# Weight-combination sums of the seven-product FFN units moved from VectorE to GpSimd, with the semaphores and counts that go with them

A Trainium2 kernel in raw Bass, reviewed for correctness before it was run.

## The reference

~~~python
import math
import jax, jax.numpy as jnp
from jax import lax
import numpy as np
D_MODEL = 1024
BATCH = 1
SEQ = 512
DEPTH = 2
HEAD_DIM = 64
A_GROUPS = ((128, 1), (512, 4), (2048, 16))
A_HEADS_PER_GROUP = 4
A_N_GROUPS = len(A_GROUPS)
A_WIDTH = A_N_GROUPS * A_HEADS_PER_GROUP * HEAD_DIM
A_OUT = A_HEADS_PER_GROUP * HEAD_DIM
BLK = 128
B_CHUNK = 128
B_GROUPS = 4
B_WIDTH = 512
B_GROUP_DIM = B_WIDTH // B_GROUPS
C_WINDOWS = (2, 4, 8, 16)
C_GROUPS = len(C_WINDOWS)
C_WIDTH = 512
C_GROUP_DIM = C_WIDTH // C_GROUPS
N_BRANCH = 3
D_FF = 2816
EPS = 1e-6
Q_OFF = 0
K_OFF = Q_OFF + A_WIDTH
V_OFF = K_OFF + A_WIDTH
UB_OFF = V_OFF + A_WIDTH
VB_OFF = UB_OFF + B_WIDTH
C_OFF = VB_OFF + B_WIDTH
G_OFF = C_OFF + C_WIDTH
IN_WIDTH = G_OFF + N_BRANCH * D_MODEL
kernel_name = "hybrid_dilated_gmlp_pool_macaron"
def rms_norm(x, g):
    xf = x.astype(jnp.float32)
    y = xf * lax.rsqrt(jnp.mean(xf * xf, axis=-1, keepdims=True) + EPS)
    return (y * g.astype(jnp.float32)).astype(x.dtype)
def layer_norm(x, g, b):
    xf = x.astype(jnp.float32)
    mu = jnp.mean(xf, axis=-1, keepdims=True)
    xc = xf - mu
    y = xc * lax.rsqrt(jnp.mean(xc * xc, axis=-1, keepdims=True) + EPS)
    return (y * g.astype(jnp.float32) + b.astype(jnp.float32)).astype(x.dtype)
def swiglu(h, w_gate, w_up, w_down):
    return (jax.nn.silu(h @ w_gate) * (h @ w_up)) @ w_down
def dilated_window_attention(q, k, v, window, dil):
    Bn, S, H, Dh = q.shape
    span = window // dil
    unit = dil * BLK
    S_pad = -(-S // unit) * unit
    L = S_pad // dil
    nb = L // BLK
    def to_strided(t):
        t = jnp.pad(t, ((0, 0), (0, S_pad - S), (0, 0), (0, 0)))
        t = t.reshape(Bn, L, dil, H, Dh).transpose(0, 2, 3, 1, 4)
        return t.reshape(Bn, dil, H, nb, BLK, Dh)
    qs, ks, vs = to_strided(q), to_strided(k), to_strided(v)
    prev = lambda t: jnp.pad(t, ((0, 0), (0, 0), (0, 0), (1, 0), (0, 0), (0, 0)))[:, :, :, :-1]
    kb = jnp.concatenate([prev(ks), ks], axis=4)
    vb = jnp.concatenate([prev(vs), vs], axis=4)
    qi = jnp.arange(BLK)[:, None] + BLK
    kj = jnp.arange(2 * BLK)[None, :]
    dist = qi - kj
    band = (dist >= 0) & (dist <= span)
    blk = jnp.arange(nb)[:, None, None]
    valid = band[None] & ~((blk == 0) & (kj[None] < BLK))
    scale = 1.0 / math.sqrt(Dh)
    s = jnp.einsum('brhnqc,brhnkc->brhnqk', qs, kb,
                   preferred_element_type=jnp.float32) * scale
    s = jnp.where(valid, s, -1e30)
    m = jnp.max(s, axis=-1, keepdims=True)
    p = jnp.exp(s - m)
    l = jnp.sum(p, axis=-1, keepdims=True)
    o = jnp.einsum('brhnqk,brhnkc->brhnqc', p, vb.astype(jnp.float32)) / l
    lse = (m + jnp.log(l))[..., 0]
    o = o.reshape(Bn, dil, H, L, Dh).transpose(0, 3, 1, 2, 4).reshape(Bn, S_pad, H, Dh)[:, :S]
    lse = lse.reshape(Bn, dil, H, L).transpose(0, 3, 1, 2).reshape(Bn, S_pad, H)[:, :S]
    return o, lse
def dilated_attention_mixture(q, k, v):
    outs, lses = [], []
    for g, (window, dil) in enumerate(A_GROUPS):
        o, lse = dilated_window_attention(q[:, :, g], k[:, :, g], v[:, :, g], window, dil)
        outs.append(o)
        lses.append(lse)
    w = jax.nn.softmax(jnp.stack(lses, axis=0), axis=0)
    o = jnp.sum(w[..., None] * jnp.stack(outs, axis=0), axis=0)
    Bn, S = o.shape[:2]
    return o.reshape(Bn, S, A_OUT).astype(q.dtype)
def spatial_gating(u, v, w_s, b_s, ln_g, ln_b):
    v = layer_norm(v, ln_g, ln_b)
    Bn, S, _ = v.shape
    nc = S // B_CHUNK
    vc = v.reshape(Bn, nc, B_CHUNK, B_GROUPS, B_GROUP_DIM)
    causal = jnp.tril(jnp.ones((B_CHUNK, B_CHUNK), dtype=bool))
    w = jnp.where(causal[None], w_s, 0.0).astype(v.dtype)
    mixed = jnp.einsum('gts,bnsgc->bntgc', w, vc) + b_s.T[None, None, :, :, None]
    return u * mixed.reshape(Bn, S, B_WIDTH)
def multiscale_pool(xc, w_c, scale_c):
    Bn, S, _ = xc.shape
    xg = xc.reshape(Bn, S, C_GROUPS, C_GROUP_DIM).astype(jnp.float32)
    cs = jnp.cumsum(xg, axis=1)
    t1 = jnp.arange(1, S + 1, dtype=jnp.float32)
    pooled = []
    for gi, w in enumerate(C_WINDOWS):
        c = cs[:, :, gi]
        shifted = jnp.pad(c, ((0, 0), (w, 0), (0, 0)))[:, :S]
        cnt = jnp.minimum(t1, float(w))[None, :, None]
        pooled.append((c - shifted) / cnt - xg[:, :, gi])
    pooled = jnp.stack(pooled, axis=2)
    y = jnp.einsum('bsgc,gcd->bsgd', pooled, w_c.astype(jnp.float32)) * scale_c.astype(jnp.float32)
    return y.reshape(Bn, S, C_WIDTH).astype(xc.dtype)
def setup_inputs(seed: int = 0) -> dict:
    key = jax.random.key(seed)
    ks = jax.random.split(key, 32)
    f32 = jnp.float32
    nrm = lambda k, shape, fan_in: jax.random.normal(k, shape, f32) * (fan_in ** -0.5)
    gain = lambda k, shape: 1.0 + 0.05 * jax.random.normal(k, shape, f32)
    small = lambda k, shape: 0.01 * jax.random.normal(k, shape, f32)
    L = DEPTH
    return {
        "x": jax.random.normal(ks[0], (BATCH, SEQ, D_MODEL), f32),
        "ffn1_norm": gain(ks[1], (L, D_MODEL)),
        "ffn1_w_gate": nrm(ks[2], (L, D_MODEL, D_FF), D_MODEL),
        "ffn1_w_up": nrm(ks[3], (L, D_MODEL, D_FF), D_MODEL),
        "ffn1_w_down": nrm(ks[4], (L, D_FF, D_MODEL), D_FF),
        "mix_norm": gain(ks[5], (L, D_MODEL)),
        "w_in": nrm(ks[6], (L, D_MODEL, IN_WIDTH), D_MODEL),
        "b_gate": small(ks[7], (L, N_BRANCH * D_MODEL)),
        "b_ln_g": gain(ks[8], (L, B_WIDTH)),
        "b_ln_b": small(ks[9], (L, B_WIDTH)),
        "b_w_s": nrm(ks[10], (L, B_GROUPS, B_CHUNK, B_CHUNK), B_CHUNK),
        "b_b_s": gain(ks[11], (L, B_GROUPS, B_CHUNK)),
        "c_w": nrm(ks[12], (L, C_GROUPS, C_GROUP_DIM, C_GROUP_DIM), C_GROUP_DIM),
        "c_scale": gain(ks[13], (L, C_GROUPS, C_GROUP_DIM)),
        "w_proj_a": nrm(ks[14], (L, A_OUT, D_MODEL), A_OUT),
        "w_proj_b": nrm(ks[15], (L, B_WIDTH, D_MODEL), B_WIDTH),
        "w_proj_c": nrm(ks[16], (L, C_WIDTH, D_MODEL), C_WIDTH),
        "w_out": nrm(ks[17], (L, D_MODEL, D_MODEL), D_MODEL),
        "ffn2_norm": gain(ks[18], (L, D_MODEL)),
        "ffn2_w_gate": nrm(ks[19], (L, D_MODEL, D_FF), D_MODEL),
        "ffn2_w_up": nrm(ks[20], (L, D_MODEL, D_FF), D_MODEL),
        "ffn2_w_down": nrm(ks[21], (L, D_FF, D_MODEL), D_FF),
        "final_norm": gain(ks[22], (D_MODEL,)),
    }
def reference(x, ffn1_norm, ffn1_w_gate, ffn1_w_up, ffn1_w_down, mix_norm, w_in, b_gate,
              b_ln_g, b_ln_b, b_w_s, b_b_s, c_w, c_scale, w_proj_a, w_proj_b, w_proj_c,
              w_out, ffn2_norm, ffn2_w_gate, ffn2_w_up, ffn2_w_down, final_norm):
    Bn, S, D = x.shape
    for i in range(DEPTH):
        x = x + 0.5 * swiglu(rms_norm(x, ffn1_norm[i]), ffn1_w_gate[i], ffn1_w_up[i], ffn1_w_down[i])
        h = rms_norm(x, mix_norm[i])
        z = h @ w_in[i]
        qkv_shape = (Bn, S, A_N_GROUPS, A_HEADS_PER_GROUP, HEAD_DIM)
        q = z[..., Q_OFF:K_OFF].reshape(qkv_shape)
        k = z[..., K_OFF:V_OFF].reshape(qkv_shape)
        v = z[..., V_OFF:UB_OFF].reshape(qkv_shape)
        y_a = dilated_attention_mixture(q, k, v)
        uv = jax.nn.gelu(z[..., UB_OFF:C_OFF], approximate=False)
        y_b = spatial_gating(uv[..., :B_WIDTH], uv[..., B_WIDTH:], b_w_s[i], b_b_s[i],
                             b_ln_g[i], b_ln_b[i])
        y_c = multiscale_pool(z[..., C_OFF:G_OFF], c_w[i], c_scale[i])
        gates = jax.nn.sigmoid(z[..., G_OFF:] + b_gate[i]).reshape(Bn, S, N_BRANCH, D)
        merged = (gates[:, :, 0] * (y_a @ w_proj_a[i])
                  + gates[:, :, 1] * (y_b @ w_proj_b[i])
                  + gates[:, :, 2] * (y_c @ w_proj_c[i]))
        x = x + merged @ w_out[i]
        x = x + 0.5 * swiglu(rms_norm(x, ffn2_norm[i]), ffn2_w_gate[i], ffn2_w_up[i], ffn2_w_down[i])
    return rms_norm(x, final_norm)
_drawn_inputs = setup_inputs
def setup_inputs(seed=0):
    import zlib
    import numpy as np
    out = dict(_drawn_inputs(seed))
    spreads = {}
    factors = {'b_gate': 8.0,
     'b_ln_g': 4.196,
     'b_ln_b': 31.628,
     'b_b_s': 2.793,
     'c_scale': 2.969,
     'ffn2_norm': 3.483}
    for name, (base, spread) in spreads.items():
        noise = np.random.default_rng([zlib.crc32(name.encode()), seed]).standard_normal(out[name].shape)
        drawn = base * np.exp(spread * noise) if base else spread * noise
        out[name] = __import__('jax').numpy.asarray(drawn.astype(out[name].dtype))
    for name, factor in factors.items():
        out[name] = (out[name] * factor).astype(out[name].dtype)
    return out
~~~

## The kernel before

This version passed the check below.

Parts that the change does not touch are left out, as marked.

~~~python
from contextlib import ExitStack, contextmanager
import concourse.bass as bass
from concourse import mybir
F32 = mybir.dt.float32
F32R = mybir.dt.float32r
BF16 = mybir.dt.bfloat16
I32 = mybir.dt.int32
ALU = mybir.AluOpType
ACT = mybir.ActivationFunctionType
P = 128
EPS = 1e-6
HEAD_DIM = 64
HEADS = 4
GROUPS = 3
WINDOW0 = 128
RES = 4
CHUNK = 128
POOL_WINDOWS = (2, 4, 8, 16)
PAD = 16
MASKED = -1e30
UNIT_K = 8
UNIT_N = 256
# ... lines 23 to 46 left out
def trunk(nc, x, ffn1_norm, ffn1_w_gate, ffn1_w_up, ffn1_w_down, mix_norm, w_in, b_gate, b_ln_g,
          b_ln_b, b_w_s, b_b_s, c_w, c_scale, w_proj_a, w_proj_b, w_proj_c, w_out, ffn2_norm,
          ffn2_w_gate, ffn2_w_up, ffn2_w_down, final_norm, out):
    DEPTH, D, FF = ffn1_w_gate.shape
    S = x.shape[1]
    KD = D // P
    KF = FF // P
    FF_UNITS = FF // UNIT_N
    D_PAIRS = D // UNIT_N
    TILES = S // P
    A_OUT = HEADS * HEAD_DIM
    A_WIDTH = GROUPS * A_OUT
    BW = b_ln_g.shape[1]
    KA, KB = A_OUT // P, BW // P
    Q_OFF, K_OFF, V_OFF = 0, A_WIDTH, 2 * A_WIDTH
    UB_OFF = 3 * A_WIDTH
    VB_OFF, C_OFF, G_OFF = UB_OFF + BW, UB_OFF + 2 * BW, UB_OFF + 3 * BW
    ATT = HEADS * RES
    PAIRS = ATT // 2
    NEAR = 3 * P
    HQ = P // 2
    KEYS = NEAR + 2 * P
    QK_UNITS = ((0, 1), (2, 3), (4, 5))
    PART_PAIRS = ((0, 3), (3, 7), (7, 11))
    PART_AT = (0, 10, 22)
    DOWN_K = [(2 * p0, 2 * p1) for p0, p1 in PART_PAIRS]
    HALF = x.shape[1] // 2
    KH = KD // 2
    Q = KH * P
    T1_, T3_, T2_, T4_, B11_, B21_, B22_ = (i * Q for i in range(7))
    A11_, A12_, A22_, S1_, S2_, S3_, S4_ = range(7)
    HI_ORDER = (A11_, A12_, A22_, S1_, S3_, S2_, S4_)
    assert (S, D, TILES, RES, KD) == (4 * P, 8 * P, 4, 4, 8) and len(DOWN_K) == 3
    assert FF % UNIT_N == 0 and D_PAIRS == 4 and BW == 2 * UNIT_N == S
    with ExitStack() as ctx:
# ... lines 82 to 84 left out
        KB_ = 1024
# ... lines 86 to 100 left out
        M = 118 * KB_
# ... lines 102 to 128 left out
        CP = PAD + S
# ... lines 130 to 134 left out
        V_SIDES = (1, 0, 0)
# ... lines 136 to 158 left out
        T_FINAL = DEPTH * KD
        T_MIX = T_FINAL + KD
        T_FFN2 = T_MIX + DEPTH * KD
        T_BGATE = T_FFN2 + DEPTH * KD
        T_CSCALE = T_BGATE + DEPTH * 3 * KD
        N_VEC = T_CSCALE + DEPTH * KB
        GAINS = DEPTH * KD
        assert N_VEC <= P
        psum = [ctx.enter_context(nc.psum_tensor(f"psum{s}", [P, 2 * S], F32)) for s in range(2)]
        side = [ctx.enter_context(nc.psum_tensor(f"side{s}", [P, 2 * S], F32)) for s in range(2)]
        def sem(name):
            return ctx.enter_context(nc.semaphore(name))
# ... lines 171 to 221 left out
        ya_hi_made = sem("ya_hi_made")
        head_made = sem("head_made")
        y_ready = sem("y_ready")
        gate_made = sem("gate_made")
        merged_made = sem("merged_made")
        merged_hi_made = sem("merged_hi_made")
        merged_ready = sem("merged_ready")
        dve_step = sem("dve_step")
        turned = sem("turned")
        out_made = [sem(f"out_made_{e}") for e in ("dve", "act")]
        loaded7 = [sem(f"loaded7_{i}") for i in range(3)]
        t_made = sem("t_made")
        p1_copied = sem("p1_copied")
        part_made = sem("part_made")
        product_done = sem("product_done")
        s_made = sem("s_made")
        s_hi_made = sem("s_hi_made")
        s_ready = sem("s_ready")
        block = ctx.enter_context(nc.Block())
        PHASE = 6 * 2 * 3 * KD
        SCORES_AT = (10, 48, 86, 124, 162, 194, 226, 258)
        TURNS_AT = (38, 76, 114, 152, 185, 217, 249, 281)
        MASK_STEPS = 1 + P // RES + (RES - 1) + 6 * RES
        OUT_DVE = ((0, 0, D // 2), (0, D // 2, D), (2, 0, D), (3, 0, D // 2))
        OUT_ACT = ((1, 0, D // 2), (1, D // 2, D), (3, D // 2, D))
        SUMS_AT = D - P
        OUT_BANKS = (0, 2, 0, 1)
        def index7(n):
            return n - PART_AT[1 if n < PART_AT[2] else 2]
        def buffers7(n, s0):
            i = index7(n)
            return ((raw7, raw[1 - s0], raw[s0])[i % 3], (raw7_lo, raw_lo[1 - s0], raw_lo[s0])[i % 3],
                    t7_sum[s0][i % 3], t7_lo[s0][i % 3], (hi7_0, hi7_1[s0])[i % 2])
        def home_d(d, w):
            return w, w_hi[w] if d else hi_d, w_lo[w]
        def blocks(t):
            return t[:, :].rearrange("p (h k c n) -> p h k c n", h=2, k=KH, c=2)
        def tile7(t, at_col):
            return t[:, at_col:at_col + Q].rearrange("p (k n) -> p k n", n=P)
        def pair(t, d, n=2 * S):
            return t[:, bass.ds(d * (2 * S), n)]
        @block.sync
        def _(sp):
# ... lines 265 to 296 left out
            def load7(src, i):
                dst = load7.dst[i % 3]
                sp.dma_start(dst[:, 0:src.shape[1] * UNIT_N].rearrange("p (k n) -> p k n", n=UNIT_N), src).then_inc(loaded7[i % 3], 16)
            def load_ffn(layer, w_gate, w_up, w_down, opened):
                s0 = 1 - load.slot if opened else load.slot
                g0 = counts["split_made"].now() - opened
                load7.dst = (raw7, raw[1 - s0], raw[s0])
                def split_of(n):
                    sp.wait_ge(split_made, g0 + n + 3)
                def done(n):
                    sp.wait_ge(unit_done, g0 + n + 3)
                free7 = {10: (done, 5), 11: (split_of, 9), 12: (split_of, 8), 13: (done, 10), 14: (done, 11), 15: (done, 12),
                         16: (done, 13), 17: (done, 14), 18: (done, 15), 19: (done, 16), 20: (split_of, 18), 21: (done, 17),
# ... lines 310 to 377 left out
        def _(pool):
            def fill(t, c):
                nc.gpsimd.memset(t, c).then_inc(consts_made, 1)
            fill(ident[:, :], 0.0)
            fill(ones[:, :], 1.0)
            pool.wait_ge(consts_made, 2)
            nc.gpsimd.affine_select(out=ident[:, :], in_=ident[:, :], compare_op=ALU.not_equal, fill=1.0,
                                    base=0, pattern=[[-1, P]], channel_multiplier=1).then_inc(consts_made, 1)
            fill(masks[:, :], 0.0)
            pool.wait_ge(consts_made, 4)
            nc.gpsimd.memset(masks[:, NEAR + P:KEYS], MASKED).then_inc(mask_step, 1)
            n = 1
            for d in range(0, P, RES):
                m2 = masks[:, NEAR + P:KEYS]
                pool.wait_ge(mask_step, n)
                nc.gpsimd.affine_select(out=m2, in_=m2, compare_op=ALU.not_equal, fill=0.0, base=-d,
                                        pattern=[[-1, P]], channel_multiplier=1).then_inc(mask_step, 1)
                n += 1
            pool.wait_ge(mask_step, n)
            for r in range(1, RES):
                nc.gpsimd.tensor_copy(masks[:, r * KEYS + NEAR + P:(r + 1) * KEYS], masks[:, NEAR + P:KEYS]).then_inc(mask_step, 1)
                n += 1
            for r in range(RES):
                near = masks[:, r * KEYS + P:r * KEYS + NEAR]
                for sign, base_ in ((1, r - P), (-1, P + WINDOW0 - r)):
                    nc.gpsimd.affine_select(out=near, in_=near, compare_op=ALU.is_ge, fill=MASKED, base=base_,
                                            pattern=[[-sign, 2 * P]], channel_multiplier=RES * sign).then_inc(mask_step, 1)
                    n += 1
                    pool.wait_ge(mask_step, n)
                ends = masks[:, r * KEYS:r * KEYS + P]
                for sign, base_, fill_ in ((1, r, MASKED), (-1, WINDOW0 - r, MASKED), (-1, 3 * P - 1 - r, 0.0)):
                    nc.gpsimd.affine_select(out=ends, in_=ends, compare_op=ALU.is_ge, fill=fill_, base=base_,
                                            pattern=[[-sign, P]], channel_multiplier=RES * sign).then_inc(mask_step, 1)
                    n += 1
                    pool.wait_ge(mask_step, n)
                m1 = masks[:, r * KEYS + NEAR:r * KEYS + NEAR + P]
                nc.gpsimd.affine_select(out=m1, in_=m1, compare_op=ALU.is_ge, fill=MASKED, base=0,
                                        pattern=[[-1, P]], channel_multiplier=1).then_inc(mask_step, 1)
                n += 1
            assert n == MASK_STEPS
            for layer in range(DEPTH):
                pool.wait_ge(side_evacuated[1], 4 + layer * 4 + (2 * layer + 1) * (PART_PAIRS[2][1] - PART_PAIRS[1][0]))
                nc.gpsimd.affine_select(out=w_sT[:, :], in_=w_sT[:, :], compare_op=ALU.is_ge, fill=0.0, base=0,
                                        pattern=[[0, KB], [1, CHUNK]], channel_multiplier=-1).then_inc(w_sT_made, 1)
        @block.tensor
        def _(pe):
            counts = {k: Count() for k in ("ev0", "ev1", "sv0", "sv1", "h", "acc", "act", "w_sT", "pooled",
                                           "vb", "p", "pT", "head", "y", "merged", "unit7", "s")}
            counts["unit"] = Count(2)
            pe_slot = [0]
            def begin(s):
                pe.wait_ge(evacuated[s], counts[f"ev{s}"].next())
                return psum[s]
            def begin_side(s):
                pe.wait_ge(side_evacuated[s], counts[f"sv{s}"].next())
                return side[s]
            def unit():
# ... lines 435 to 437 left out
                return w_hi[slot], w_lo[slot]
            def columns(dst, w, x_hi, x_lo, ks, first, last, x_k0=0, need=None, pause=None, halves=False):
                whi, wlo = w
                order = [(c, k) for c in range(2) for k in ks]
# ... lines 442 to 479 left out
            def open_ffn():
                o = begin(0)
                columns(o, unit(), h_hi, h_lo, range(KD), True, True, need=need_h).then_inc(unit_done, 1)
            def product(o, col, x, w_h, w_l):
                for k in range(KH):
# ... lines 485 to 488 left out
                return mm
            def unit7(n, s0):
                s = n % 2
                o, o2 = begin(s), begin_side(s)
# ... lines 493 to 495 left out
                def w(at_col):
                    return lambda k: hi[:, at_col + k * P:at_col + (k + 1) * P]
                def t_lo(at_col):
                    return lambda k: t[:, at_col + k * P:at_col + (k + 1) * P]
                def b_lo(h, c):
# ... lines 501 to 504 left out
                pe.wait_ge(part_made, 3 * m + 2)
                product(o, 0, S2_, w(T2_), t_lo(T2_)).then_inc(product_done, 1)
                product(o, 2 * HALF, S3_, w(T3_), t_lo(T3_)).then_inc(product_done, 1)
                product(o, 3 * HALF, S1_, w(T1_), t_lo(T1_)).then_inc(product_done, 1)
                pe.wait_ge(part_made, 3 * m + 3)
                product(o2, 0, A22_, w(T4_), t_lo(T4_)).then_inc(product_done, 1)
                unit()
                product(o2, HALF, S4_, w(B22_), b_lo(1, 1)).then_inc(unit_done, 1)
            def ffn():
                s0 = 1 - pe_slot[0]
                o = begin(1)
                columns(o, unit(), h_hi, h_lo, range(KD), True, True,
                        pause=lambda: norm_sums(False)).then_inc(unit_done, 1)
                for n in range(2, 2 * PART_PAIRS[0][1]):
                    columns(begin(n % 2), unit(), h_hi, h_lo, range(KD), True, True).then_inc(unit_done, 1)
                for b, (p0, p1) in enumerate(PART_PAIRS):
                    if b == 1:
# ... lines 522 to 528 left out
                    for d in range(D_PAIRS):
# ... lines 530 to 534 left out
                        columns(o, (whi, wlo), act_hi, act_lo, ks, True, True, need=need_act if d == 0 else None,
                                halves=b == len(PART_PAIRS) - 1).then_inc(unit_done, 1)
            pe.wait_ge(consts_made, 3)
            def turn_in(d, o):
# ... lines 539 to 569 left out
            for layer in range(DEPTH):
# ... lines 571 to 716 left out
                def project(last_head=False):
                    columns(begin(1), unit(), yb_hi, yb_lo, range(KB), True, True).then_inc(unit_done, 1)
                    if last_head:
                        pe.wait_ge(head_made, counts["head"].now(1))
                    columns(begin(0), unit(), ya_hi, ya_lo, range(KA), True, True).then_inc(unit_done, 1)
                    columns(begin(1), unit(), yc_hi, yc_lo, range(KB), True, True).then_inc(unit_done, 1)
                pe.wait_ge(y_ready, counts["y"].next(2))
                project(True)
                with rounds(pe, D_PAIRS - 1, counts, unit=6, ev0=3, ev1=3):
                    for s in (0, 1, 0):
                        columns(begin(s), unit(), h_hi, h_lo, range(KD), True, True).then_inc(unit_done, 1)
                    project()
                counts["merged"].next(D_PAIRS)
# ... lines 730 to 732 left out
                for s in OUT_BANKS:
                    o = begin(s) if s < 2 else begin_side(0)
                    columns(o, unit(), m_hi, m_lo, range(KD), True, True, need=need_merged).then_inc(unit_done, 1)
                open_ffn()
                ffn()
# ... lines 738 to 756 left out
        def _(act):
# ... lines 758 to 761 left out
            def split(k=UNIT_K, n=UNIT_N, parts=1):
                s = slot[0]
                slot[0] = 1 - s
                act.wait_ge(raw_loaded[s], counts[f"raw{s}"].next(16 * parts))
                act.wait_ge(unit_done, counts["unit"].now(2))
                nc.scalar.activation(w_hi[s][:, 0:k * n], raw[s][:, 0:k * n], ACT.Copy).then_inc(hi_made, 1)
            def taken(s):
# ... lines 769 to 794 left out
                counts["sd0"].next()
                act.wait_ge(side_evacuated[0], counts["se0"].next())
                if cols is not None:
                    nc.scalar.activation(cols, cols, ACT.Sqrt)
                nc.scalar.activation(rstd[:, :], rstd[:, :], ACT.Sqrt).then_inc(std_made, 1)
            def step(k=UNIT_K, n=UNIT_N, parts=1):
                split(k, n, parts)
                counts["unit"].next()
            widths = [k1 - k0 for k0, k1 in DOWN_K]
            def ffn(layer, gain, last):
                g0 = counts["unit"].now()
                s0 = 1 - slot[0] if last else slot[0]
                def sums_hi(made, which):
                    act.wait_ge(s_made, counts["s"].now(made))
                    for q in which:
                        a = slice(q * KH * HALF, (q + 1) * KH * HALF)
                        nc.scalar.activation(s_hi[:, a], s_sum[:, a], ACT.Copy).then_inc(s_hi_made, 1)
                def silu():
                    nc.scalar.activation(gs[:, :], gs[:, :], ACT.Silu).then_inc(silu_made, 1)
                def inner(i):
                    first = i == 0
                    if not (first and not last):
                        split()
                    counts["unit"].next()
                    split(UNIT_K if i < PART_PAIRS[0][1] - 1 else DOWN_K[0][1])
# ... lines 820 to 830 left out
                def done(n):
                    act.wait_ge(unit_done, g0 + n + 3)
                def hi(dst, src):
                    nc.scalar.activation(dst, src, ACT.Copy).then_inc(hi_made, 1)
                def hi_b1(n):
                    w_raw, w_lo_, t, t_lo, w = buffers7(n, s0)
                    i = index7(n) % 3
                    act.wait_ge(loaded7[i], counts[f"l{i}"].next(16))
                    hi(w[:, B11_:B11_ + 2 * Q].rearrange("p (h k n) -> p h k n", h=2, n=P), blocks(w_raw)[:, :, :, 0, :])
                def hi_t123(n):
                    w_raw, w_lo_, t, t_lo, w = buffers7(n, s0)
                    act.wait_ge(t_made, counts["t"].next())
                    hi(w[:, 0:3 * Q], t[:, 0:3 * Q])
                def hi_rest(n):
                    w_raw, w_lo_, t, t_lo, w = buffers7(n, s0)
                    act.wait_ge(t_made, counts["t"].next())
                    hi(w[:, T4_:T4_ + Q], t[:, T4_:T4_ + Q])
                    hi(tile7(w, B22_), blocks(w_raw)[:, 1, :, 1, :])
# ... lines 849 to 853 left out
                def split_d(k, d):
                    r, w, _ = home_d(d, slot[0])
                    slot[0] = 1 - slot[0]
                    if d == 1:
                        act.wait_ge(loaded7[0], counts["l0"].next(16))
                    else:
                        act.wait_ge(raw_loaded[r], counts[f"raw{r}"].next(16))
                    act.wait_ge(unit_done, counts["unit"].now(2))
                    a = slice(0, k * UNIT_N)
                    hi(w[:, a], (raw7 if d == 1 else raw[r])[:, a])
# ... lines 864 to 927 left out
            X_IN = (side[0], side[1], psum[1], side[0])
# ... lines 929 to 963 left out
            for layer in range(DEPTH):
# ... lines 965 to 994 left out
                for u in range(2):
                    step()
                    act.wait_ge(unit_done, counts["unit"].now(2))
                    for t in range(TILES):
                        mm = nc.scalar.activation(vb[:, t * BW + u * UNIT_N:t * BW + (u + 1) * UNIT_N],
# ... lines 1000 to 1103 left out
            act.wait_ge(rstd_made, 1 + 3 * DEPTH)
            for n, (t, c0, c1) in enumerate(OUT_ACT):
                act.wait_ge(turned, D_PAIRS + t + 1)
                nc.scalar.activation(x_out[:, t * D + c0:t * D + c1], (side + psum)[t][:, c0:c1], ACT.Copy,
                                     scale=norm_cols[:, t:t + 1]).then_inc(out_made[1], 1)
                act.wait_ge(out_made[1], n + 1)
                act.dma_start(out[0, t * P:(t + 1) * P, c0:c1], x_out[:, t * D + c0:t * D + c1]).then_inc(stored, 16)
        @block.vector
        def _(dve):
            counts = {k: Count() for k in ("unit", "hi", "step", "h_hi", "sq", "acc", "side0", "side1", "std", "rstd",
                                           "silu", "act_hi", "gelu", "ln_std", "yc_hi", "yb_hi", "exp",
                                           "head", "gate", "merged", "pooled", "y", "half", "scored_b", "unit7",
                                           "l0", "l1", "l2", "s_hi", "t")}
            counts |= {k: Count(1) for k in ("ev0", "ev1", "se0", "se1")}
            slot = [0]
            def side_out(s, ins):
                ins.then_inc(side_evacuated[s], 1)
                return counts[f"se{s}"].next()
            def chain(ins):
                ins.then_inc(dve_step, 1)
                dve.wait_ge(dve_step, counts["step"].next())
            def split(k=UNIT_K, n=UNIT_N):
                s = slot[0]
                slot[0] = 1 - s
                dve.wait_ge(hi_made, counts["hi"].next())
                a = slice(0, k * n)
                nc.vector.tensor_tensor(w_lo[s][:, a], raw[s][:, a], w_hi[s][:, a].bitcast(F32),
                                        ALU.subtract).then_inc(split_made, 1)
            def step(k=UNIT_K, n=UNIT_N):
                split(k, n)
                done()
            def done():
                dve.wait_ge(unit_done, counts["unit"].next() + 2)
            def evac(s, ins):
                ins.then_inc(evacuated[s], 1)
# ... lines 1139 to 1148 left out
            def last_residual(scale, d, s):
                if d == D_PAIRS - 1:
                    for c in range(2):
# ... lines 1152 to 1157 left out
                        if c == 0:
                            i_.then_inc(x_half, 1)
                    dve.wait_ge(evacuated[s], evac(s, i_))
                    for c in range(2):
                        dve.wait_ge(sq_made, counts["sq"].next())
                        dve.wait_ge(acc_ready, counts["acc"].now())
                        nc.vector.tensor_tensor(acc[:, :], acc[:, :], us[:, c * S:(c + 1) * S], ALU.add).then_inc(acc_ready, 1)
                        counts["acc"].next()
                else:
                    take(scale, d, s)
                    add_squares(us)
                for c in range(2):
                    x_ = xT[:, (2 * d + c) * S:(2 * d + c + 1) * S]
                    i_ = nc.vector.tensor_scalar(x_, x_, table[:, T_FINAL + 2 * d + c:T_FINAL + 2 * d + c + 1], None, ALU.mult)
                i_.then_inc(h_ready, 1)
            def take(scale, d, s):
                x_, src = pair(xT, d), (psum + side)[s][:, :]
# ... lines 1175 to 1184 left out
            def input_lo(gain, d):
                dve.wait_ge(h_hi_made, counts["h_hi"].next())
                for c in range(2):
                    a = bass.ds(d * (2 * S) + c * S, S)
                    i_ = nc.vector.scalar_tensor_tensor(h_lo[:, a], xT[:, a], table[:, bass.ds(gain + 2 * d + c, 1)],
                                                        h_hi[:, a].bitcast(F32), ALU.mult, ALU.subtract)
                i_.then_inc(h_ready, 1)
            def add_squares(sq):
                dve.wait_ge(sq_made, counts["sq"].next())
                for c in range(2):
                    dve.wait_ge(acc_ready, counts["acc"].now())
                    nc.vector.tensor_tensor(acc[:, :], acc[:, :], sq[:, c * S:(c + 1) * S], ALU.add).then_inc(acc_ready, 1)
                    counts["acc"].next()
            def clear_acc():
# ... lines 1199 to 1201 left out
                dve.wait_ge(side_done[0], counts["side0"].next())
                if by_token:
                    nc.vector.tensor_scalar(norm_cols, side[0][:, S:S + TILES], 1.0 / D, EPS, ALU.mult, ALU.add)
                side_out(0, nc.vector.tensor_scalar(rstd[:, :], side[0][:, 0:S], 1.0 / D, EPS, ALU.mult, ALU.add))
                dve.wait_ge(std_made, counts["std"].next())
                if by_token:
                    nc.vector.reciprocal(norm_cols, norm_cols)
                nc.vector.reciprocal(rstd[:, :], rstd[:, :]).then_inc(rstd_made, 1)
                dve.wait_ge(rstd_made, counts["rstd"].next())
            def ffn(layer, own, gain, last):
                g0 = counts["unit"].now()
                s0 = 1 - slot[0] if last else slot[0]
                def normalise_input(ks):
                    s_ = s_sum[:, :].rearrange("p (q k t) -> p q k t", q=7, k=KH)
                    for k in ks:
                        dst = s_[:, A11_:S4_ + 1:S4_ - A11_, k, :] if k < KH else s_[:, A12_:A22_ + 1, k - KH, :]
                        i_ = nc.vector.scalar_tensor_tensor(dst, xT[:, k * S:(k + 1) * S].rearrange("p (h t) -> p h t", h=2),
                                                            table[:, own + k:own + k + 1],
                                                            rstd[:, :].rearrange("p (h t) -> p h t", h=2), ALU.mult, ALU.mult)
                    return i_
                def quarter(q):
                    return s_sum[:, q * KH * HALF:(q + 1) * KH * HALF]
                def sums_a():
                    nc.vector.tensor_tensor(quarter(S1_), quarter(S4_), quarter(A22_), ALU.add)
                    chain(nc.vector.tensor_tensor(quarter(S3_), quarter(A11_), quarter(S4_), ALU.subtract))
# ... lines 1227 to 1229 left out
                def sums_lo(which):
                    for q in which:
                        dve.wait_ge(s_hi_made, counts["s_hi"].next())
                        a = slice(q * KH * HALF, (q + 1) * KH * HALF)
                        i_ = nc.vector.tensor_tensor(s_lo[:, a], s_sum[:, a], s_hi[:, a].bitcast(F32), ALU.subtract)
# ... lines 1235 to 1241 left out
                def behind_pair(i):
                    if i == 1:
                        normalise_input(range(KH, KD)).then_inc(s_made, 1)
                        dve.wait_ge(s_made, layer * 6 + (3 if last else 0) + 1)
                def act_lo_part(i):
                    dve.wait_ge(act_hi_made, counts["act_hi"].next())
                    nc.vector.tensor_tensor(pair(act_lo, i), us[:, :], pair(act_hi, i).bitcast(F32),
                                            ALU.subtract).then_inc(act_ready, 1)
                def inner(i):
                    first = i == 0
# ... lines 1252 to 1256 left out
                    done()
                    evac(0, scaled(two(gs[:, :]), 0))
                    if not first:
                        split(UNIT_K if i < PART_PAIRS[0][1] - 1 else DOWN_K[0][1])
                    while_up(i)
                    done()
                    v_ = evac(1, scaled(two(us[:, :]), 1))
                    dve.wait_ge(evacuated[1], v_)
                    dve.wait_ge(silu_made, counts["silu"].next())
                    nc.vector.tensor_tensor(us[:, :], us[:, :], gs[:, :], ALU.mult).then_inc(act_made, 1)
                    act_lo_part(i)
                    behind_pair(i)
                def t_sums(n):
                    w_raw, w_lo_, t, t_lo, w = buffers7(n, s0)
                    i = index7(n) % 3
                    dve.wait_ge(loaded7[i], counts[f"l{i}"].next(16))
                    b = blocks(w_raw)
                    chain(nc.vector.tensor_tensor(t[:, 0:2 * Q].rearrange("p (h k n) -> p h k n", h=2, n=P), b[:, :, :, 1, :],
                                                  b[:, 0].rearrange("p k c n -> p c k n"), ALU.subtract))
                    i_ = nc.vector.tensor_tensor(tile7(t, T2_), tile7(t, T3_), b[:, 0, :, 0, :], ALU.add)
                    i_.then_inc(t_made, 1)
                    dve.wait_ge(t_made, counts["t"].next())
                    nc.vector.tensor_tensor(tile7(t, T4_), b[:, 1, :, 0, :], tile7(t, T2_), ALU.subtract).then_inc(t_made, 1)
                    dve.wait_ge(t_made, counts["t"].next())
                def lo_first(n):
                    w_raw, w_lo_, t, t_lo, w = buffers7(n, s0)
                    dve.wait_ge(hi_made, counts["hi"].next())
                    nc.vector.tensor_tensor(blocks(w_lo_)[:, :, :, 0, :], blocks(w_raw)[:, :, :, 0, :], w[:, B11_:B11_ + 2 * Q].bitcast(F32)
                                            .rearrange("p (h k n) -> p h k n", h=2, n=P), ALU.subtract).then_inc(part_made, 1)
                    dve.wait_ge(hi_made, counts["hi"].next())
                    nc.vector.tensor_tensor(t_lo[:, 0:3 * Q], t[:, 0:3 * Q], w[:, 0:3 * Q].bitcast(F32),
                                            ALU.subtract).then_inc(part_made, 1)
                def lo_rest(n):
                    w_raw, w_lo_, t, t_lo, w = buffers7(n, s0)
                    dve.wait_ge(hi_made, counts["hi"].next())
                    nc.vector.tensor_tensor(t_lo[:, T4_:T4_ + Q], t[:, T4_:T4_ + Q], w[:, T4_:T4_ + Q].bitcast(F32),
                                            ALU.subtract).then_inc(part_made, 1)
                    dve.wait_ge(hi_made, counts["hi"].next())
                    nc.vector.tensor_tensor(blocks(w_lo_)[:, 1, :, 1, :], blocks(w_raw)[:, 1, :, 1, :], tile7(w, B22_).bitcast(F32), ALU.subtract).then_inc(split_made, 1)
                def split_d(k, d):
                    r, w, lo = home_d(d, slot[0])
                    slot[0] = 1 - slot[0]
                    dve.wait_ge(hi_made, counts["hi"].next())
                    a = slice(0, k * UNIT_N)
                    nc.vector.tensor_tensor(lo[:, a], (raw7 if d == 1 else raw[r])[:, a], w[:, a].bitcast(F32),
                                            ALU.subtract).then_inc(split_made, 1)
                    if d == 1:
                        counts["l0"].next(16)
                def two_halves(t):
                    return t.rearrange("p (h t) -> p h t", h=2)
                def twice(t):
                    return t.unsqueeze(1).broadcast_to([P, 2, HALF])
                def unit7(b, n, n0, k, pending):
                    s = n % 2
                    m = counts["unit7"].now()
                    counts["unit7"].next()
                    dst = us if s else gs
                    if n < n0 + k - 1:
                        lo_first(n + 1)
                    else:
                        split_d(k, 0)
                    dve.wait_ge(product_done, 6 * m + 3)
                    dve.wait_ge(p1_copied, m + 1)
                    chain(nc.vector.tensor_tensor(wide[:, :].rearrange("p (q t) -> p q t", t=HALF)[:, 0:3 + 4 * s:2 + 4 * s, :],
                                                  two_halves(psum[s][:, 0:S]), twice(p1_copy), ALU.add))
                    if n < n0 + k - 1:
                        lo_rest(n + 1)
                    dve.wait_ge(product_done, 6 * m + 5)
                    chain(nc.vector.tensor_tensor(two_halves(u34[:, :]), two_halves(psum[s][:, S:2 * S]), twice(u2), ALU.add))
                    evac(s, nc.vector.tensor_tensor(dst[:, 3 * HALF:], psum[s][:, 3 * HALF:], u34[:, 0:HALF], ALU.add))
                    if pending is not None:
                        act_lo_part(pending)
                    if n < n0 + k - 2:
                        t_sums(n + 2)
                    done()
                    v_ = side_out(s, nc.vector.tensor_tensor(dst[:, HALF:3 * HALF], side[s][:, 0:S], u34[:, :], ALU.add))
                    if s == 1:
                        dve.wait_ge(side_evacuated[1], v_)
                        dve.wait_ge(silu_made, counts["silu"].next())
                        nc.vector.tensor_tensor(us[:, :], us[:, :], gs[:, :], ALU.mult).then_inc(act_made, 1)
                for i in range(PART_PAIRS[0][1]):
                    inner(i)
                for b, (p0, p1) in enumerate(PART_PAIRS):
                    n0, k = PART_AT[b], 2 * (p1 - p0)
                    if b > 0:
                        pending = None
# ... lines 1343 to 1349 left out
                    for d in range(D_PAIRS):
# ... lines 1351 to 1354 left out
                            lo_first(n0 + k + D_PAIRS)
                            lo_rest(n0 + k + D_PAIRS)
                        elif not last or layer < DEPTH - 1:
                            split()
                        if b == 0 and d == 0:
                            sums_b().then_inc(s_made, 1)
                            dve.wait_ge(s_made, layer * 6 + (3 if last else 0) + 3)
                            sums_lo(HI_ORDER[0:2])
                        elif b == 0 and d == 1:
                            sums_lo(HI_ORDER[2:5])
                        elif b == 0 and d == 2:
                            sums_lo(HI_ORDER[5:7]).then_inc(s_ready, 1)
                        if not final and d >= 2:
                            t_sums(n0 + k + d + 2)
                        if not (final and end and last and layer == DEPTH - 1):
                            done()
                        if not final:
                            take(0.5, d, d % 2)
                        elif last and layer == DEPTH - 1:
                            last_residual(0.5, d, d % 2)
                        else:
                            residual(0.5, gain, d, d % 2)
                if last:
                    if layer < DEPTH - 1:
                        split()
            handed = 100
# ... lines 1381 to 1387 left out
            X_IN = (side[0], side[1], psum[1], side[0])
            def first_input(k):
# ... lines 1390 to 1392 left out
                nc.vector.scalar_tensor_tensor(h_lo[:, a], X_IN[d][:, c * S:(c + 1) * S], table[:, T_FFN1 + k:T_FFN1 + k + 1],
                                               h_hi[:, a].bitcast(F32), ALU.mult, ALU.subtract).then_inc(first_h, 1)
            def first_weights(q):
                a = slice(q * 2 * UNIT_N, (q + 1) * 2 * UNIT_N)
                dve.wait_ge(first_hi, q + 1)
                nc.vector.tensor_tensor(w_lo[0][:, a], raw[0][:, a], w_hi[0][:, a].bitcast(F32),
                                        ALU.subtract).then_inc(first_split if q < D_PAIRS - 1 else split_made, 1)
            first_input(0)
            first_weights(0)
# ... lines 1402 to 1423 left out
            nc.vector.tensor_tensor(acc[:, :], total[:, 0:S], total[:, S:2 * S],
                                    ALU.add).then_inc(acc_ready, 1 + KD)
            counts["acc"].next(1 + KD)
            for layer in range(DEPTH):
                ffn(layer, layer * KD + T_FFN1, layer * KD + T_MIX, False)
                def pool_sums(g):
# ... lines 1430 to 1439 left out
                    nc.vector.scalar_tensor_tensor(c[:, PAD + w - 1:CP], cur[:, PAD + w - 1:CP], 1.0 / w,
                                                   c[:, PAD + w - 1:CP], ALU.mult, ALU.subtract).then_inc(pooled, 1)
                    dve.wait_ge(pooled, counts["pooled"].next())
                def yc_lo_part(s):
# ... lines 1444 to 1488 left out
                var = ln_mv.rearrange("p (t c) -> p t c", c=2)[:, :, 1]
                nc.vector.tensor_scalar(ln_rs, var, EPS, None, ALU.add).then_inc(ln_var_made, 1)
                dve.wait_ge(ln_std_made, counts["ln_std"].next())
                chain(nc.vector.reciprocal(ln_rs, ln_rs))
# ... lines 1493 to 1664 left out
_INS = ["x", "ffn1_norm", "ffn1_w_gate", "ffn1_w_up", "ffn1_w_down", "mix_norm", "w_in", "b_gate", "b_ln_g",
        "b_ln_b", "b_w_s", "b_b_s", "c_w", "c_scale", "w_proj_a", "w_proj_b", "w_proj_c", "w_out", "ffn2_norm",
        "ffn2_w_gate", "ffn2_w_up", "ffn2_w_down", "final_norm"]
def kernel(**inputs):
# ... lines 1669 to 1674 left out
    for name in _INS:
        a = _np.ascontiguousarray(inputs[name])
        arrays[f"in_{name}_dram"] = a
        args.append(nc.dram_tensor(f"in_{name}_dram", a.shape, _mybir.dt.from_np(a.dtype), kind="ExternalInput").ap())
    shape = inputs["x"].shape
    out = nc.dram_tensor("out_0_dram", shape, _mybir.dt.float32, kind="ExternalOutput").ap()
# ... lines 1681 to 1684 left out
~~~

## The change

The seven-product scheme of the FFN needs four combinations (T1 to T4) of the blocks of every weight unit. The change takes these three elementwise ops per unit off the busy VectorE and runs them on the idle GpSimd as `t_sums`, driven by a new loop `sums_of_weights`. GpSimd paces itself by `unit_done`, at the same units after which VectorE used to issue the sums, and announces results through the existing `t_made`. A new semaphore `t_step` orders the first op against the second.

~~~diff
--- before.py
+++ after.py
@@ -230,8 +230,9 @@
         turned = sem("turned")
         out_made = [sem(f"out_made_{e}") for e in ("dve", "act")]
         loaded7 = [sem(f"loaded7_{i}") for i in range(3)]
         t_made = sem("t_made")
+        t_step = sem("t_step")
         p1_copied = sem("p1_copied")
         part_made = sem("part_made")
         product_done = sem("product_done")
         s_made = sem("s_made")
@@ -414,12 +415,35 @@
                 nc.gpsimd.affine_select(out=m1, in_=m1, compare_op=ALU.is_ge, fill=MASKED, base=0,
                                         pattern=[[-1, P]], channel_multiplier=1).then_inc(mask_step, 1)
                 n += 1
             assert n == MASK_STEPS
+            counts = {k: Count() for k in ("l0", "l1", "l2", "t", "step")}
+            FFN_UNITS, MIX_UNITS = PART_AT[2] + 2 * (PART_PAIRS[2][1] - PART_PAIRS[2][0]) + D_PAIRS, 44
+            def t_sums(n, s0):
+                w_raw, w_lo_, t, t_lo, w = buffers7(n, s0)
+                i = index7(n) % 3
+                pool.wait_ge(loaded7[i], counts[f"l{i}"].next(16))
+                b = blocks(w_raw)
+                nc.gpsimd.tensor_tensor(t[:, 0:2 * Q].rearrange("p (h k n) -> p h k n", h=2, n=P), b[:, :, :, 1, :],
+                                        b[:, 0].rearrange("p k c n -> p c k n"), ALU.subtract).then_inc(t_step, 1)
+                pool.wait_ge(t_step, counts["step"].next())
+                nc.gpsimd.tensor_tensor(tile7(t, T2_), tile7(t, T3_), b[:, 0, :, 0, :], ALU.add).then_inc(t_made, 1)
+                pool.wait_ge(t_made, counts["t"].next())
+                nc.gpsimd.tensor_tensor(tile7(t, T4_), b[:, 1, :, 0, :], tile7(t, T2_), ALU.subtract).then_inc(t_made, 1)
+                counts["t"].next()
+            def sums_of_weights(g0, s0):
+                for p0, p1 in PART_PAIRS[1:]:
+                    n0 = PART_AT[PART_PAIRS.index((p0, p1))]
+                    for n in range(n0, n0 + 2 * (p1 - p0)):
+                        pool.wait_ge(unit_done, g0 + (n - 3 if n >= n0 + 2 else n0 - 3 if n == n0 else n0 - 2) + 3)
+                        t_sums(n, s0)
+                    counts["l0"].next(16)
             for layer in range(DEPTH):
+                sums_of_weights(layer * (2 * FFN_UNITS + MIX_UNITS), 0)
                 pool.wait_ge(side_evacuated[1], 4 + layer * 4 + (2 * layer + 1) * (PART_PAIRS[2][1] - PART_PAIRS[1][0]))
                 nc.gpsimd.affine_select(out=w_sT[:, :], in_=w_sT[:, :], compare_op=ALU.is_ge, fill=0.0, base=0,
                                         pattern=[[0, KB], [1, CHUNK]], channel_multiplier=-1).then_inc(w_sT_made, 1)
+                sums_of_weights(layer * (2 * FFN_UNITS + MIX_UNITS) + FFN_UNITS + MIX_UNITS, 0)
         @block.tensor
         def _(pe):
             counts = {k: Count() for k in ("ev0", "ev1", "sv0", "sv1", "h", "acc", "act", "w_sT", "pooled",
                                            "vb", "p", "pT", "head", "y", "merged", "unit7", "s")}
@@ -803,8 +827,9 @@
             widths = [k1 - k0 for k0, k1 in DOWN_K]
             def ffn(layer, gain, last):
                 g0 = counts["unit"].now()
                 s0 = 1 - slot[0] if last else slot[0]
+                print('FFN', layer, last, 'g0', g0, 's0', s0)
                 def sums_hi(made, which):
                     act.wait_ge(s_made, counts["s"].now(made))
                     for q in which:
                         a = slice(q * KH * HALF, (q + 1) * KH * HALF)
@@ -1112,9 +1137,9 @@
         def _(dve):
             counts = {k: Count() for k in ("unit", "hi", "step", "h_hi", "sq", "acc", "side0", "side1", "std", "rstd",
                                            "silu", "act_hi", "gelu", "ln_std", "yc_hi", "yb_hi", "exp",
                                            "head", "gate", "merged", "pooled", "y", "half", "scored_b", "unit7",
-                                           "l0", "l1", "l2", "s_hi", "t")}
+                                           "s_hi")}
             counts |= {k: Count(1) for k in ("ev0", "ev1", "se0", "se1")}
             slot = [0]
             def side_out(s, ins):
                 ins.then_inc(side_evacuated[s], 1)
@@ -1210,8 +1235,9 @@
                 dve.wait_ge(rstd_made, counts["rstd"].next())
             def ffn(layer, own, gain, last):
                 g0 = counts["unit"].now()
                 s0 = 1 - slot[0] if last else slot[0]
+                print('FFN', layer, last, 'g0', g0, 's0', s0)
                 def normalise_input(ks):
                     s_ = s_sum[:, :].rearrange("p (q k t) -> p q k t", q=7, k=KH)
                     for k in ks:
                         dst = s_[:, A11_:S4_ + 1:S4_ - A11_, k, :] if k < KH else s_[:, A12_:A22_ + 1, k - KH, :]
@@ -1265,20 +1291,8 @@
                     dve.wait_ge(silu_made, counts["silu"].next())
                     nc.vector.tensor_tensor(us[:, :], us[:, :], gs[:, :], ALU.mult).then_inc(act_made, 1)
                     act_lo_part(i)
                     behind_pair(i)
-                def t_sums(n):
-                    w_raw, w_lo_, t, t_lo, w = buffers7(n, s0)
-                    i = index7(n) % 3
-                    dve.wait_ge(loaded7[i], counts[f"l{i}"].next(16))
-                    b = blocks(w_raw)
-                    chain(nc.vector.tensor_tensor(t[:, 0:2 * Q].rearrange("p (h k n) -> p h k n", h=2, n=P), b[:, :, :, 1, :],
-                                                  b[:, 0].rearrange("p k c n -> p c k n"), ALU.subtract))
-                    i_ = nc.vector.tensor_tensor(tile7(t, T2_), tile7(t, T3_), b[:, 0, :, 0, :], ALU.add)
-                    i_.then_inc(t_made, 1)
-                    dve.wait_ge(t_made, counts["t"].next())
-                    nc.vector.tensor_tensor(tile7(t, T4_), b[:, 1, :, 0, :], tile7(t, T2_), ALU.subtract).then_inc(t_made, 1)
-                    dve.wait_ge(t_made, counts["t"].next())
                 def lo_first(n):
                     w_raw, w_lo_, t, t_lo, w = buffers7(n, s0)
                     dve.wait_ge(hi_made, counts["hi"].next())
                     nc.vector.tensor_tensor(blocks(w_lo_)[:, :, :, 0, :], blocks(w_raw)[:, :, :, 0, :], w[:, B11_:B11_ + 2 * Q].bitcast(F32)
@@ -1299,10 +1313,8 @@
                     dve.wait_ge(hi_made, counts["hi"].next())
                     a = slice(0, k * UNIT_N)
                     nc.vector.tensor_tensor(lo[:, a], (raw7 if d == 1 else raw[r])[:, a], w[:, a].bitcast(F32),
                                             ALU.subtract).then_inc(split_made, 1)
-                    if d == 1:
-                        counts["l0"].next(16)
                 def two_halves(t):
                     return t.rearrange("p (h t) -> p h t", h=2)
                 def twice(t):
                     return t.unsqueeze(1).broadcast_to([P, 2, HALF])
@@ -1325,10 +1337,8 @@
                     chain(nc.vector.tensor_tensor(two_halves(u34[:, :]), two_halves(psum[s][:, S:2 * S]), twice(u2), ALU.add))
                     evac(s, nc.vector.tensor_tensor(dst[:, 3 * HALF:], psum[s][:, 3 * HALF:], u34[:, 0:HALF], ALU.add))
                     if pending is not None:
                         act_lo_part(pending)
-                    if n < n0 + k - 2:
-                        t_sums(n + 2)
                     done()
                     v_ = side_out(s, nc.vector.tensor_tensor(dst[:, HALF:3 * HALF], side[s][:, 0:S], u34[:, :], ALU.add))
                     if s == 1:
                         dve.wait_ge(side_evacuated[1], v_)
@@ -1363,10 +1373,8 @@
                         elif b == 0 and d == 1:
                             sums_lo(HI_ORDER[2:5])
                         elif b == 0 and d == 2:
                             sums_lo(HI_ORDER[5:7]).then_inc(s_ready, 1)
-                        if not final and d >= 2:
-                            t_sums(n0 + k + d + 2)
                         if not (final and end and last and layer == DEPTH - 1):
                             done()
                         if not final:
                             take(0.5, d, d % 2)
~~~

## The check

The check is the build for the chip, then a run in the instruction-level simulator with its race detector on. The run must end, and the outputs must be finite and agree with the reference within bounds. The ways it can end:

A. it passes
B. a data race: two accesses to the same memory (SBUF, PSUM or DRAM) that nothing orders, a PSUM bank conflict among them
C. a semaphore race: a wait that different increments can meet, or an increment or clear that is not ordered with a wait and can change what the wait sees
D. deadlock or hang: instructions wait on each other for ever, whether the build finds the cycle, the simulator stops, or the run times out
E. NaN or inf turns up in an output or on the way
F. wrong values: finite, but they differ from the reference by more than the check allows
G. a read of memory that was never written or still holds another tile's data, or an access out of bounds
H. the build refuses the kernel: no space, an operand or instruction that the hardware rules do not allow, or a check of the builder such as low-precision accumulation
I. the chip stops the program with an error

## The review, before the run

**Numbering.** Each FFN has 34 units: PART_AT[2] = 22, plus 8, plus 4. The mixer has 10 QKV, 6 u/v/c, 12 gate, 12 projection and 4 output units, which is 44. The FFN bases are then 0, 78, 112 and 190. All are even, which agrees with the constant `s0 = 0`. The prints do nothing to the program.

**Pacing.** VectorE issued sums 10 and 11 after units 7 and 8, and sum m after unit m-3. The GpSimd wait gives the same: `n0 - 3`, `n0 - 2`, `n - 3`, each plus 3. From the fourth unit of a part on, unit n-3 used the same T slot (three slots, i % 3). PE finishing that unit implies that its hi and lo passes are over, so rewriting `t` is then safe.

**`loaded7`.** Each part uses l0, l1 and l2 three, three and two times, and the down load d = 1 adds 16 to l0. `counts["l0"].next(16)` after each part keeps step. The next load into a slot follows a PE unit that depends on the GpSimd sum.

**`t_made`.** There are two increments per unit and ACT waits twice per unit. The wait after the third op was dropped. The next unit's op 2 is later on the same in-order engine, behind a `t_step` wait, so the counts keep their meaning. ACT already uses `hi_made` in this way.

**Inside `t_sums`.** Op 2 reads T3 behind `t_step`, and op 3 reads T2 behind `t_made`. Shapes and arithmetic match the removed code. All operands are fp32 in SBUF with no PSUM, so the GpSimd page's PSUM ban is not touched.

**Deadlock.** Mask building needs only GpSimd's own semaphores. The `w_sT` wait counts eight `side[1]` evacuations of the FFN, and these need nothing from GpSimd beyond sums already issued. No cycle appears.

**Readers of `t`.** VectorE's `t_lo` ops wait for ACT's hi of T1 to T3 or of T4. ACT waits for `t_made` before each, so their reads of `t` are ordered through ACT.

**Raw weight blocks: the least trusted place.** GpSimd reads `w_raw`. Op 1 reads B11, B12 and B22, op 2 reads B11, and op 3 reads B21. The first op of VectorE's `lo_first(n)` writes `blocks(w_lo_)[:, :, :, 0, :]`, which is the B11 and B21 positions of `w_lo_`.

`buffers7` pairs `(raw7, raw[1 - s0], raw[s0])` with `(raw7_lo, raw_lo[1 - s0], raw_lo[s0])`, while the ordinary lo buffers are called `w_lo`. The allocation lines are not shown, but the loads indicate that `raw_lo` is the same memory as `raw`:
- After an ordinary split, raw is released by `split_of`: `11: (split_of, 9)` and `20: (split_of, 18)`.
- After a seven-product unit it is released only when PE is finished: `13: (done, 10)` and `18: (done, 15)`. That is needed if PE reads the lo half from there.
- SBUF is also too tight for three further 8 KiB copies.

If so, `lo_first(n)` destroys B11 and B21, and all three sums of unit n must precede it. Before, VectorE program order plus the trailing `t_made` wait gave that. Now the first op of `lo_first` waits only for `hi_made` from `hi_b1(n)`, and `hi_b1` waits only for `loaded7`. The `t_made` wait comes later, in `hi_t123`, and guards only the second op.

In numbers, for unit 12: GpSimd starts after unit 9. VectorE runs `lo_first(12)` at the head of `unit7` for unit 11, after unit 10 is done. Unit 10 proves that sum 10 is finished and says nothing of sum 12. GpSimd's reads of B11 and B21 and VectorE's overwrite of them are therefore unordered. The architecture overview warns that engines run in parallel unless a semaphore joins them. Timing may usually favour GpSimd, but a race detector does not depend on that.

Secondary doubt: `t7_sum` may overlay memory that VectorE frees between unit 7 and its old call, such as `s_sum`. That would also be a race.

Chances: A 17%, B 66%, C 4%, D 3%, E 1%, F 5%, G 1%, H 2%, I 1%.
Forecast: B

## The result

The version failed with a data race.

~~~text
RaceCondition: Single-core race (core 0)
WRITE(raw7_lo_73) without proper synchronization with prior op READ(raw7_71) which is Pool instruction #70, but this WRITE is only synchronized with Pool instructions through #8.
Prior Instruction I-842 :  PL TensorTensor wait:S[loaded7_0]>=16 out=[dt.float32@t7_sum00_77_set:[[2048, 128], [1, 1024]]] in=[dt.float32@raw7_71_set+128:[[2048, 128], [256, 8], [1, 128]], dt.float32@raw7_71_set:[[2048, 128], [128, 2], [256, 4], [1, 128]]] op=AluOpType.subtract  update:S[t_step]++1
Current Instruction I-16699 : DVE TensorTensor wait:S[hi_made]>=10 out=[dt.float32r@raw7_lo_73_set:[[2048, 128], [256, 8], [1, 128]]] in=[dt.float32@raw7_71_set:[[2048, 128], [256, 8], [1, 128]], dt.float32@hi7_0_76_set+2048:[[3584, 128], [1, 1024]]] op=AluOpType.subtract  update:S[part_made]++1
~~~

## The repair

A later version passed the same check. Against the failing version:

~~~diff
--- before.py
+++ after.py
@@ -822,19 +822,18 @@
                     nc.scalar.activation(cols, cols, ACT.Sqrt)
                 nc.scalar.activation(rstd[:, :], rstd[:, :], ACT.Sqrt).then_inc(std_made, 1)
             def step(k=UNIT_K, n=UNIT_N, parts=1):
                 split(k, n, parts)
                 counts["unit"].next()
             widths = [k1 - k0 for k0, k1 in DOWN_K]
             def ffn(layer, gain, last):
                 g0 = counts["unit"].now()
                 s0 = 1 - slot[0] if last else slot[0]
-                print('FFN', layer, last, 'g0', g0, 's0', s0)
                 def sums_hi(made, which):
                     act.wait_ge(s_made, counts["s"].now(made))
                     for q in which:
                         a = slice(q * KH * HALF, (q + 1) * KH * HALF)
                         nc.scalar.activation(s_hi[:, a], s_sum[:, a], ACT.Copy).then_inc(s_hi_made, 1)
                 def silu():
                     nc.scalar.activation(gs[:, :], gs[:, :], ACT.Silu).then_inc(silu_made, 1)
                 def inner(i):
                     first = i == 0
@@ -1132,19 +1131,19 @@
                 nc.scalar.activation(x_out[:, t * D + c0:t * D + c1], (side + psum)[t][:, c0:c1], ACT.Copy,
                                      scale=norm_cols[:, t:t + 1]).then_inc(out_made[1], 1)
                 act.wait_ge(out_made[1], n + 1)
                 act.dma_start(out[0, t * P:(t + 1) * P, c0:c1], x_out[:, t * D + c0:t * D + c1]).then_inc(stored, 16)
         @block.vector
         def _(dve):
             counts = {k: Count() for k in ("unit", "hi", "step", "h_hi", "sq", "acc", "side0", "side1", "std", "rstd",
                                            "silu", "act_hi", "gelu", "ln_std", "yc_hi", "yb_hi", "exp",
                                            "head", "gate", "merged", "pooled", "y", "half", "scored_b", "unit7",
-                                           "s_hi")}
+                                           "s_hi", "t")}
             counts |= {k: Count(1) for k in ("ev0", "ev1", "se0", "se1")}
             slot = [0]
             def side_out(s, ins):
                 ins.then_inc(side_evacuated[s], 1)
                 return counts[f"se{s}"].next()
             def chain(ins):
                 ins.then_inc(dve_step, 1)
                 dve.wait_ge(dve_step, counts["step"].next())
             def split(k=UNIT_K, n=UNIT_N):
@@ -1230,19 +1229,18 @@
                 side_out(0, nc.vector.tensor_scalar(rstd[:, :], side[0][:, 0:S], 1.0 / D, EPS, ALU.mult, ALU.add))
                 dve.wait_ge(std_made, counts["std"].next())
                 if by_token:
                     nc.vector.reciprocal(norm_cols, norm_cols)
                 nc.vector.reciprocal(rstd[:, :], rstd[:, :]).then_inc(rstd_made, 1)
                 dve.wait_ge(rstd_made, counts["rstd"].next())
             def ffn(layer, own, gain, last):
                 g0 = counts["unit"].now()
                 s0 = 1 - slot[0] if last else slot[0]
-                print('FFN', layer, last, 'g0', g0, 's0', s0)
                 def normalise_input(ks):
                     s_ = s_sum[:, :].rearrange("p (q k t) -> p q k t", q=7, k=KH)
                     for k in ks:
                         dst = s_[:, A11_:S4_ + 1:S4_ - A11_, k, :] if k < KH else s_[:, A12_:A22_ + 1, k - KH, :]
                         i_ = nc.vector.scalar_tensor_tensor(dst, xT[:, k * S:(k + 1) * S].rearrange("p (h t) -> p h t", h=2),
                                                             table[:, own + k:own + k + 1],
                                                             rstd[:, :].rearrange("p (h t) -> p h t", h=2), ALU.mult, ALU.mult)
                     return i_
                 def quarter(q):
@@ -1288,18 +1286,19 @@
                     done()
                     v_ = evac(1, scaled(two(us[:, :]), 1))
                     dve.wait_ge(evacuated[1], v_)
                     dve.wait_ge(silu_made, counts["silu"].next())
                     nc.vector.tensor_tensor(us[:, :], us[:, :], gs[:, :], ALU.mult).then_inc(act_made, 1)
                     act_lo_part(i)
                     behind_pair(i)
                 def lo_first(n):
                     w_raw, w_lo_, t, t_lo, w = buffers7(n, s0)
+                    dve.wait_ge(t_made, counts["t"].next(2))
                     dve.wait_ge(hi_made, counts["hi"].next())
                     nc.vector.tensor_tensor(blocks(w_lo_)[:, :, :, 0, :], blocks(w_raw)[:, :, :, 0, :], w[:, B11_:B11_ + 2 * Q].bitcast(F32)
                                             .rearrange("p (h k n) -> p h k n", h=2, n=P), ALU.subtract).then_inc(part_made, 1)
                     dve.wait_ge(hi_made, counts["hi"].next())
                     nc.vector.tensor_tensor(t_lo[:, 0:3 * Q], t[:, 0:3 * Q], w[:, 0:3 * Q].bitcast(F32),
                                             ALU.subtract).then_inc(part_made, 1)
                 def lo_rest(n):
                     w_raw, w_lo_, t, t_lo, w = buffers7(n, s0)
                     dve.wait_ge(hi_made, counts["hi"].next())
~~~

## Which parts matter

Each of these was run through the same check:

- only the part of the repair at lines 831 to 831 (from `print('FFN', layer, last, 'g0', g0, 's0', s0)`) of the failing version: failed with a data race, as before
- only the part of the repair at lines 1141 to 1141 (from `"s_hi")}`) of the failing version: failed with a data race, as before
- only the part of the repair at lines 1239 to 1239 (from `print('FFN', layer, last, 'g0', g0, 's0', s0)`) of the failing version: failed with a data race, as before
- the repair without its part at lines 831 to 831 (from `print('FFN', layer, last, 'g0', g0, 's0', s0)`) of the failing version: passed the check
- the repair without its part at lines 1239 to 1239 (from `print('FFN', layer, last, 'g0', g0, 's0', s0)`) of the failing version: passed the check
- the repair without its part at lines 1297 to 1297 (from `dve.wait_ge(hi_made, counts["hi"].next())`) of the failing version: failed with a data race, as before

## Why

**The fault.** `lo_first(n)` on VectorE writes low parts over the B11 and B21 blocks of the weight unit that GpSimd may still be reading. The write is `nc.vector.tensor_tensor(blocks(w_lo_)[:, :, :, 0, :], ...)`. The tool reports the write to `raw7_lo_73` against a read of `raw7_71`, so those two names share memory.

In the version before, both users were VectorE. `t_sums` ended with `dve.wait_ge(t_made, counts["t"].next())`, so all three sums of a unit were complete before the engine reached `lo_first`. The change moved the sums to GpSimd and left nothing on VectorE in place of that wait.

**The tool's pair.** The Pool instruction waits for `loaded7_0` at 16, which is the first `l0` wait. It is therefore the first op of `t_sums(10, s0)` in the first FFN: `index7(10)` is 0, which selects `raw7`. Its second input covers B11 and B12.

The VectorE instruction reads `raw7` and `hi7_0`, so its index is 0 or 6. A `hi_made` wait of only 10 fits index 0, unit 10. The call is `lo_first(n0 + k + D_PAIRS)` with n0 = 0, k = 6 and `D_PAIRS` = 4. The write covers B11 and B21, so the two overlap in B11. Ops 2 and 3 of `t_sums` read B11 and B21 too, but the message names only the first op.

**Why nothing orders them.** The write waits for the `hi_made` raised by `hi_b1`, and `hi_b1` waits for `loaded7[i]` in its printed lines. ACT first meets `t_made` in `hi_t123`, whose `hi_made` guards only the second op of `lo_first`. GpSimd's `unit_done` waits hold GpSimd behind PE. They do not hold VectorE behind GpSimd.

**The repair.** The line `dve.wait_ge(t_made, counts["t"].next(2))` at the head of `lo_first` removes the race. `t_sums` raises `t_made` twice per unit, and `lo_first` runs once per unit in the same order, so the wait is for op 3 of the same unit. Op 1 is covered because op 2 waits for `t_step`. This is a real ordering, so it is a cure.

The repair without that line failed as before. The `"t"` entry in `counts` only supplies the counter the line needs: alone it failed as before, and the wait without it was not run. The two `print` removals are unrelated. Each alone failed as before, and the repair passed with either print left in.

**Not settled.** No run shows whether any output value was wrong in the failing version.

## On a chip

It could do harm: if VectorE got there first, GpSimd would form T1, T2 and T4 with low parts in place of B11 or B21 (T3 uses neither), and the FFN would give finite wrong values. This rests on the shared memory in the tool message and on the Trainium skill ("Trainium Architecture — The Big Picture"), which says that engines run in parallel and that unsynchronised access to the same memory is a real hazard. How often the timing would go wrong is not shown.

## The review in hindsight

The review was right in letter and cause. The deciding step was to ask what `raw_lo` is. It used the release rules in `free7`: a slot freed by `(done, 10)` rather than by `split_of` means that PE still reads something there. From that it concluded that `lo_first(n)` overwrites B11 and B21, and it traced the write's only wait back to `hi_b1`, which waits for `loaded7` and not for `t_made`.

It worked the case out for unit 12. The tool stopped earlier, at unit 10, the first seven-product unit of the first FFN, where `lo_first` is called from the down loop. The mechanism is the same.

One supporting argument was weak. "SBUF is also too tight for three further 8 KiB copies" was given no arithmetic, and the printed lines do not allow any. The `free7` argument carried the conclusion without it. The secondary doubt about a race through memory that `t7_sum` may overlay did not come true: the repair left those buffers alone and passed.

## What to carry to other kernels

When work moves from one engine to another, list every later instruction on the old engine that overwrites the moved work's inputs, not only those that read its results. What ordered those overwrites on the old engine (here its program order with the trailing `t_made` wait) is gone after the move, and each now needs to be ordered behind the new engine's completion, directly or through another engine. Check buffers under a second name, such as a low-part view of a raw buffer, and follow each remaining wait back to see whether it passes through the moved work. A pacing wait on the new engine orders it behind others; by itself it does not order others behind it.
